# A change to a kernel

A Trainium2 kernel in Tile. Each change is traced through the code before it is run; then its result is given, and at the end why.

## The inputs

From the reference program:

~~~python
D_MODEL = 1024
BATCH = 1
SEQ = 512
DEPTH = 1
DEC_BATCH = 8
DEC_SEQ = 4
PAST_LEN = 4096
PAGE_SIZE = 128
A_WIDTH = D_MODEL // 2
A_HEAD_K = 128
A_HEADS = A_WIDTH // A_HEAD_K
A_HEAD_V = A_WIDTH // A_HEADS
A_CHUNK = 64
B_WIDTH = D_MODEL // 2
B_HEAD = 64
B_HEADS = B_WIDTH // B_HEAD
DECAY_LORA = 64
AAA_LORA = 64
GATE_LORA = 128
D_FF = 4 * D_MODEL
NORM_EPS = 1e-6
HGRN_NORM_EPS = 1e-5
GN_EPS = 64e-5
DECAY_SCALE = 0.6065306597126334
A_COLS = 4 * A_WIDTH
B_COLS = 3 * B_WIDTH + DECAY_LORA + AAA_LORA + GATE_LORA
GATE_COLS = 2 * D_MODEL
IN_COLS = A_COLS + B_COLS + GATE_COLS
kernel_name = "hgrn2_rwkv7_gated_hybrid_step"
_first_inputs = setup_inputs
_narrow_inputs = setup_inputs
~~~

The reference program's inputs, by name, type and shape:

~~~text
x_prompt: float32 [1, 512, 1024]
x_sample: float32 [8, 4, 1024]
state_hgrn: float32 [1, 8, 4, 128, 128]
state_wkv: float32 [1, 8, 8, 64, 64]
state_shift: float32 [1, 8, 1024]
norm_mix_g: float32 [1, 1024]
w_in: float32 [1, 1024, 5888]
mu_shift: float32 [1, 1792]
w_decay0: float32 [1, 512]
w_decay_up: float32 [1, 64, 512]
a0: float32 [1, 512]
w_aaa_up: float32 [1, 64, 512]
w_gate_up: float32 [1, 128, 512]
k_k: float32 [1, 512]
k_a: float32 [1, 512]
r_k: float32 [1, 8, 64]
ln_x_w: float32 [1, 512]
ln_x_b: float32 [1, 512]
lb_logits: float32 [2, 512]
hgrn_norm_w: float32 [1, 512]
w_a_out: float32 [1, 512, 1024]
w_b_out: float32 [1, 512, 1024]
w_out: float32 [1, 1024, 1024]
norm_mlp_g: float32 [1, 1024]
w_up: float32 [1, 1024, 4096]
w_down: float32 [1, 4096, 1024]
norm_final_g: float32 [1024]
~~~

## The kernel

This version passes the check below. Parts that the changes do not touch are left out, as marked.

~~~python
from contextlib import ExitStack
import concourse.bass as bass
import concourse.tile as tile
from concourse import mybir
from concourse._compat import with_exitstack
from concourse.masks import make_identity
F32 = mybir.dt.float32
F32R = mybir.dt.float32r
BF16 = mybir.dt.bfloat16
I32 = mybir.dt.int32
AF = mybir.ActivationFunctionType
ALU = mybir.AluOpType
AX = mybir.AxisListType
D = 1024
SEQ = 512
NB = 8
NT = 4
NSMP = NB * NT
TOK = SEQ + NSMP
COLS = TOK + NB
HALF = TOK // 2
BHALF = COLS // 2
BCUT = 256
A0 = 0
B0 = 2048
G0 = 3840
DSC = 0.6065306597126334
NORM_EPS = 1e-6
HGRN_EPS = 1e-5
GN_EPS = 64e-5
NS_X = 28
NS_Y = 12
NS_O = 12
NS_M = 43
NST = 4
NKEEP = 2
TORD = (1, 0, 3, 2, 4)
STARTUP = "s0 t01 n01 s1 t11 s2 t00 t10 n00 s3 t41 t21 t40 w n10 n11 t20 s4 n21 t30 n20 t31 n30 n40 n41 n31"
WPOS = 1
SQV = (1, 0, 0, 1, 1)
LOP = (1, 1, 1, 1, 1, 0, 1, 1, 1, 0)
PQ, LQ, ZQ, TQ = 0, 0, 1, 0
POOL_LO = 1
PULL = 5
NPB = 9
NPX, NPY = 8, 9
ORDER = """l0 l1 k1 c1 v1 +lo k0 c0 r0 v0 c2 r3 r1 +rw0 v3 q0 =25 f0 i0 i3 g0 +hg0 f1 i1 g1 k3 q1 +hg1 v2 G8 k2 G10
r2 +rw1 +rs =34 i2 g3 q2 G2 G1 f2 f3 =52 q3 G3 =93 G7 g2 +hs +hg3x G13 G4 G11 G15 G9 G12 G5 G6 G14 =56 +hg2 G0"""
def bc(ap, axis, n):
    sh = list(ap.shape)
    sh.insert(axis, n)
    return ap.unsqueeze(axis).to_broadcast(sh)
@with_exitstack
def hybrid_step(ctx: ExitStack, tc: tile.TileContext, i, o):
    nc = tc.nc
    V, A, P, T = nc.vector, nc.scalar, nc.gpsimd, nc.tensor
    DQ = nc.scalar
    QS = nc.sync, nc.scalar, nc.gpsimd
    uid = [0]
    def nm(s):
        uid[0] += 1
        return f"{s}{uid[0]}"
    const = ctx.enter_context(tc.tile_pool(name="const", bufs=1))
    small = ctx.enter_context(tc.tile_pool(name="small", bufs=2))
    pipe = ctx.enter_context(tc.tile_pool(name="pipe", bufs=3))
    dram = ctx.enter_context(tc.tile_pool(name="dram", bufs=1, space=bass.MemoryType.DRAM))
    psd = ctx.enter_context(tc.tile_pool(name="psd", bufs=3, space=bass.MemoryType.PSUM))
    pystack, pxstack = ExitStack(), ExitStack()
    psy = pystack.enter_context(tc.tile_pool(name="psy", bufs=2, space=bass.MemoryType.PSUM))
    pse = pxstack.enter_context(tc.tile_pool(name="pse", bufs=1, space=bass.MemoryType.PSUM))
    psr = pxstack.enter_context(tc.tile_pool(name="psr", bufs=1, space=bass.MemoryType.PSUM))
    op = ctx.enter_context(tc.tile_pool(name="op", bufs=NS_O))
    yp_ = ctx.enter_context(tc.tile_pool(name="yp", bufs=NS_Y))
    hstack = ExitStack()
    hp = hstack.enter_context(tc.tile_pool(name="hp", bufs=1))
    krp = hstack.enter_context(tc.tile_pool(name="krp", bufs=2))
    xp_ = hstack.enter_context(tc.tile_pool(name="xp", bufs=NS_X))
    def S(n, dt=F32, name="s"):
        return xp_.tile([128, 552], dt, tag="x", name=nm(name))[:, 0:n]
    def Y(n, dt=F32, name="y"):
        return yp_.tile([128, 552], dt, tag="y", name=nm(name))[:, 0:n]
    def O(n, dt=F32, name="o"):
        return op.tile([128, 552], dt, tag="o", name=nm(name))[:, 0:n]
    def ph(name="ph"):
        return psd.tile([128, 512], F32, tag="d", name=nm(name))
    def pe(name="pe"):
        return pse.tile([128, 2, 512], F32, tag="e", name=nm(name))
    def pr(name="pr"):
        return psr.tile([128, 512], F32, tag="r", name=nm(name))
    def py(name="py"):
        return psy.tile([128, 512], F32, tag="y", name=nm(name))
    class Lane:
        def __init__(self, S, two, one):
            self.S, self.two, self.one, self.work = S, two, one, []
    turn = [0]
    def one_x(name):
        turn[0] ^= 1
        return pe(name)[:, 0] if turn[0] else pr(name)
    def two_x(name):
        t = pe(name)
        return [t[:, 0], t[:, 1]]
    LX = Lane(S, two_x, one_x)
    LY = Lane(Y, lambda name: [py(name), py(name)], py)
    def mm(out, lhsT, rhs, start=True, stop=True):
        T.matmul(out, lhsT, rhs, start=start, stop=stop)
    def act(out, in_, func=AF.Copy, **kw):
        A.activation(out=out, in_=in_, func=func, **kw)
    def tt(out, a, b, op, eng=None):
        (eng or V).tensor_tensor(out=out, in0=a, in1=b, op=op)
    def stt(out, a, s, b, op0, op1):
        V.scalar_tensor_tensor(out=out, in0=a, scalar=s, in1=b, op0=op0, op1=op1)
    def tsc(out, a, s1, op0, s2=None, op1=ALU.bypass, eng=None):
        (eng or V).tensor_scalar(out=out, in0=a, scalar1=s1, scalar2=s2, op0=op0, op1=op1)
    def rsq(x, scale=None, eps=None):
        n, m = x.shape
        y, t = (small.tile([128, 16], F32, tag=f"rs{e}", name=nm("rs"))[0:n, 0:m] for e in range(2))
        if scale is not None:
            tsc(x, x, scale, ALU.mult, eps, ALU.add)
        tsc(y.bitcast(I32), x.bitcast(I32), 1, ALU.arith_shift_right)
        tsc(y.bitcast(I32), y.bitcast(I32), -1.0, ALU.mult, 1597463007.0, ALU.add)
        for it in range(3):
            tt(t, y, y, ALU.mult)
            stt(t, t, -0.5, x, ALU.mult, ALU.mult)
            stt(x if it == 2 else y, t, 1.5, y, ALU.add, ALU.mult)
    ident = const.tile([128, 128], F32, name="ident")
    make_identity(nc, ident)
    eps_n = const.tile([128, 1], F32, name="eps_n")
# ... lines 128 to 130 left out
    def split(st):
        w = W()
        w.hi = pipe.tile([128, 1024], F32R, tag="whi", name=nm("whi"))
        w.lo = pipe.tile([128, 1024], F32R, tag="wlo", name=nm("wlo"), bufs=2)
        act(w.hi, st)
        tt(w.lo, st, w.hi.bitcast(F32), ALU.subtract)
        return w
    def load8(src, c):
        st = pipe.tile([128, 1024], F32, tag="stage", name=nm("st"), bufs=NST)
        nc.sync.dma_start(out=st.rearrange("p (k c) -> p k c", k=8),
                          in_=src[:, c:c + 128].rearrange("(k p) c -> p k c", p=128))
        return st
    warm = small.tile([128, 1], F32, tag="warm", name="warm", bufs=1)
    act(warm, eps_n, AF.Sqrt)
    xin = {}
    gm_r = Y(128, name="gm_r")[0:8]
    gmix = const.tile([128, 8], F32, name="gmix")
# ... lines 148 to 165 left out
    h_hi = hp.tile([128, 8, COLS], F32R, name="h_hi")
    h_lo = hp.tile([128, 8, COLS], F32R, name="h_lo")
    xt_d = dram.tile([128, 8, TOK], F32, name="xt_d")
    ssx = small.tile([128, 16], F32, tag="ssx", name="ssx", bufs=1)
# ... lines 170 to 182 left out
        act(s_, s_, AF.Sqrt, scale=1.0 / D, bias=eps_n[0:n])
# ... lines 184 to 188 left out
    def transposed(t, e):
        n = 128 if t < 4 else NSMP + NB
        m = 128 if t < 4 else NSMP
        px = ph("pv_px").rearrange("p (k c) -> p k c", c=128)
        for k in range(4):
            T.transpose(px[:, k, 0:n], xin[t][e][0:n, 128 * k:128 * k + 128], ident[0:n, 0:n])
        xTs[t, e] = xT = Y(512, name="xT").rearrange("p (k c) -> p k c", k=4)
        act(xT[:, :, 0:n], px[:, :, 0:n])
        QS[TQ].dma_start(out=xt_d[:, 4 * e:4 * e + 4, 128 * t:128 * t + m], in_=xT[:, :, 0:m])
# ... lines 198 to 219 left out
        def __getattr__(self, name):
            def call(*a, **kw):
                return tc.keep_in_program_order(getattr(P, name)(*a, **kw))
            return call
    late = Late()
    ones = const.tile([128, 128], F32, name="ones")
    I2 = const.tile([128, 64], F32, name="I2")
    msk = const.tile([128, 2, 64], F32, name="msk")
    lmk = const.tile([128, 6, 32], F32, name="lmk")
    smk = const.tile([128, 64], F32, name="smk")
    bmk = const.tile([128, NB], F32, name="bmk")
    hm = const.tile([128, 2], F32, name="hm")
    mneg = const.tile([128, 1], F32, name="mneg")
# ... lines 233 to 280 left out
    rst64 = const.tile([128, SEQ], BF16, name="rst64")
    V.memset(rst64, 1.0)
    V.memset(rst64.rearrange("p (n w) -> p n w", w=64)[:, :, 0:1], 0.0)
    rst128 = const.tile([128, SEQ], BF16, name="rst128")
    V.memset(rst128, 1.0)
    V.memset(rst128.rearrange("p (n w) -> p n w", w=128)[:, :, 0:1], 0.0)
    rst4 = const.tile([128, 128], BF16, name="rst4")
# ... lines 288 to 293 left out
    prm = const.tile([128, nrow], F32, name="prm")
    pofs = {}
    r0 = 0
    for name, n in rows:
        src = i[name]
        if name == "r_k":
            flat = src.rearrange("l (a h) k -> (l a) (h k)", a=4)
        else:
            flat = src.rearrange("l (a k) -> (l a) k", k=128)
        QS[PQ].dma_start(out=prm_r[r0:r0 + n, :], in_=flat)
        pofs[name] = r0
        r0 += n
    pp = pr("pv_pp")
    T.transpose(pp[:, 0:nrow], prm_r, ident[0:nrow, 0:nrow])
# ... lines 308 to 311 left out
    def pv(name, j):
        return prm[:, pofs[name] + j:pofs[name] + j + 1]
    def load4(src, c):
        st = pipe.tile([128, 1024], F32, tag="stage", name=nm("st"), bufs=NST)
        nc.sync.dma_start(out=st.rearrange("p (k c) -> p k c", k=4),
                          in_=src[:, c:c + 256].rearrange("(k p) c -> p k c", p=128))
        return st
    def gemm(ps, w_hi, w_lo, x_hi, x_lo, n, first=True, last=True, late=0):
        K = len(w_hi)
        seq = [(w_hi, x_hi), (w_lo, x_hi), (w_hi, x_lo)]
        order = [(s, k) for s in range(3) for k in range(K - late)]
        order += [(s, k) for k in range(K - late, K) for s in range(3)]
        for s, k in order:
            w, x = seq[s]
            for j in range(2):
                mm(ps[:, j, 0:n], w[k], x[k][:, j * n:(j + 1) * n],
                   start=(first and s == 0 and k == 0), stop=(last and s == 2 and k == K - 1))
    def gemm_h(w_hi, w_lo, x_hi, x_lo, cuts, name):
        K = len(w_hi)
        res = []
        for a, b in zip(cuts, cuts[1:]):
            ps = ph(name)[:, 0:b - a]
            for s, (w, x) in enumerate([(w_hi, x_hi), (w_lo, x_hi), (w_hi, x_lo)]):
                for k in range(K):
                    mm(ps, w[k], x[k][:, a:b], s == 0 and k == 0, s == 2 and k == K - 1)
            res.append(ps)
        return res
    def in_unit(c, cuts=(0, HALF, TOK), w=None):
        w = w or split(load8(i["w_in"][0], c))
        wh = [w.hi[:, 128 * k:128 * k + 128] for k in range(8)]
        wl = [w.lo[:, 128 * k:128 * k + 128] for k in range(8)]
        return gemm_h(wh, wl, [h_hi[:, k] for k in range(8)], [h_lo[:, k] for k in range(8)], cuts, "in_unit_ps")
    def b_unit(jt):
        c = BCUT if jt >= 12 else BHALF
        ps = in_unit(B0 + 128 * jt, (0, c, COLS), pre if jt == 12 else None)
        U = O(552, name="U")
        act(U[:, 0:c], ps[0])
        act(U[:, c:COLS], ps[1])
        d = O(TOK, name="d")
        us, ds = (t_[:, SEQ:TOK].rearrange("p (b t) -> p b t", b=NB) for t_ in (U, d))
        tt(d[:, 1:SEQ], U[:, 0:SEQ - 1], U[:, 1:SEQ], ALU.subtract)
        P.tensor_scalar(out=d[:, 0:1], in0=U[:, 0:1], scalar1=-1.0, scalar2=0.0, op0=ALU.mult, op1=ALU.add)
        tt(ds[:, :, 1:NT], us[:, :, 0:NT - 1], us[:, :, 1:NT], ALU.subtract, P)
        tt(ds[:, :, 0], U[:, TOK:COLS], us[:, :, 0], ALU.subtract, P)
        xm = O(TOK, name="xm")
        stt(xm, d, pv("mu_shift", jt), U[:, 0:TOK], ALU.mult, ALU.add)
        return xm
    lw = S(512, name="lw")
    QS[LQ].dma_start(out=lw, in_=i["w_gate_up"][0])
    gwh, gwl = S(512, F32R, "lwh"), S(512, F32R, "lwl")
    act(gwh, lw)
    tt(gwl, lw, gwh.bitcast(F32), ALU.subtract)
    dwa = []
    for kind in range(2):
# ... lines 366 to 369 left out
        act(w, lw)
        r = slice(64 - 64 * kind, 128 - 64 * kind)
        tt(w[r], lw[r], w[r].bitcast(F32), ALU.subtract)
        dwa.append(w)
    def lora(kind, p):
        ps = pe("lora_ps")[:, :, 0:HALF]
        c = slice(128 * p, 128 * p + 128)
        if kind == 2:
            seq = [(gwh, gd_h), (gwl, gd_h), (gwh, gd_l)]
        else:
            r = slice(64 * kind, 64 * kind + 64)
            seq = [(dwa[kind], wa_h[kind]), (dwa[kind][r], wa_l[r])]
        for s_, (w, x) in enumerate(seq):
            for j in range(2):
                mm(ps[:, j], w[:, c], x[:, j * HALF:(j + 1) * HALF], s_ == 0, s_ == len(seq) - 1)
        return ps
    wa_l, gd_h, gd_l = (S(TOK, F32R, "lx") for _ in range(3))
    wa_h = [S(TOK, F32R, "lx") for _ in range(2)]
    def lora_in(kind):
        x = b_unit(12 + kind)
        if kind:
            act(x, x, AF.Tanh, scale=0.5)
            tsc(x, x, 0.5, ALU.mult, 0.5, ALU.add, eng=P)
            act(gd_h, x)
            tt(gd_l, x, gd_h.bitcast(F32), ALU.subtract)
            return
        act(x[0:64, :], x[0:64, :], AF.Tanh)
        xs = O(TOK, name="xs")
        for h in range(2):
            r, q = slice(64 * h, 64 * h + 64), slice(64 - 64 * h, 128 - 64 * h)
            act(wa_h[h][r], x[r])
            (nc.sync, DQ)[h].dma_start(out=xs[q], in_=x[r])
            act(wa_h[h][q], xs[q])
            tt(wa_l[r], x[r], wa_h[h][r].bitcast(F32), ALU.subtract)
    def h2(ap):
        return ap.rearrange("p (j n) -> p j n", j=2)
    KR, prep, fin = {}, set(), set()
    pcs = small.tile([128, 4, 8], F32, tag="pcs", name="pcs", bufs=1)
    bones = const.tile([128, 128], F32R, name="bones")
    bz = S(128, name="bz")
    P.memset(bz, 0.0)
    for h in range(2):
        P.memset(bz[64 * h:64 * h + 64, 64 * h:64 * h + 64], 1.0)
    act(bones, bz)
    zb_d = [dram.tile([4, 16, 32, 32], F32, name=f"zb_d{g}") for g in range(2)]
    xz_d = [dram.tile([4, 16, 32, 32], F32, name=f"xz_d{g}") for g in range(2)]
    gb_d = dram.tile([128, 4, TOK], F32, name="gb_d")
    bv, zb, Az, Ar, chan, VU, av, BE, yo = ({} for _ in range(9))
    zero = S(512, name="zero")
    P.memset(zero, 0.0)
    for g in range(2):
        QS[ZQ].dma_start(out=xz_d[g].rearrange("k b s t -> (k b s t)").rearrange("(p n) -> p n", p=128), in_=zero)
    gs = const.tile([128, 8, 4, NSMP], F32, name="gs")
    sa_d = dram.tile([128, 2, 2, TOK], F32, name="sa_d")
    def decay_and_a(p, sig, al):
        for e, (x, b) in enumerate(((sig, "w_decay0"), (al, "a0"))):
            act(h2(x), lora(e, p), AF.Tanh, scale=0.5, bias=pv(b, p))
            tsc(x, x, 0.5, ALU.mult, 0.5, ALU.add, eng=P)
    sig, al = {}, {}
    def first_pairs():
        for p in range(4):
            gB = S(TOK, name="gB")
            act(h2(gB), lora(2, p))
            DQ.dma_start(out=gb_d[:, p, :], in_=gB)
            yield
        for p in (0, 1):
            sig[p], al[p] = S(TOK, name="sig"), S(TOK, name="al")
            decay_and_a(p, sig[p], al[p])
            yield
    def later_pairs():
        for p in (2, 3):
            x = [S(TOK, name="sa") for _ in range(2)]
            decay_and_a(p, *x)
            for e in range(2):
                nc.sync.dma_start(out=sa_d[:, p - 2, e, :], in_=x[e])
            yield
    def halves(x):
        hi, lo = S(TOK, F32R, "sxh"), S(TOK, F32R, "sxl")
        act(hi, x)
        tt(lo, x, hi.bitcast(F32), ALU.subtract, P if POOL_LO else V)
        return hi, lo
    def head_sums(hi, lo):
        ps = pe("head_sums_ps")[:, :, 0:HALF]
        for k, y in enumerate((hi, lo)):
            for j in range(2):
                mm(ps[:, j], bones, y[:, j * HALF:(j + 1) * HALF], k == 0, k == 1)
        return ps
    def rw_batch(pairs, xk, xr, xv):
        nrm, sqp = {}, {}
        for p in pairs:
            sq = S(TOK, name="sq")
            act(sq, xk[p], AF.Square, scale=pv("k_k", p))
            sqp[p] = halves(sq)
        yield
        for p in pairs:
            nrm[p] = S(TOK, name="nrm")
            act(h2(nrm[p]), head_sums(*sqp[p]), AF.Sqrt)
        yield
        for p in pairs:
            if p >= 2:
                sig[p], al[p] = S(TOK, name="sig"), S(TOK, name="al")
                for e, x in enumerate((sig[p], al[p])):
                    nc.sync.dma_start(out=x, in_=sa_d[:, p - 2, e, :])
        for q, p in enumerate(pairs):
            tsc(nrm[p], nrm[p], 1e-12, ALU.max)
            V.reciprocal(out=nrm[p], in_=nrm[p])
            kkn = S(TOK, name="kkn")
            stt(kkn, xk[p], pv("k_k", p), nrm[p], ALU.mult, ALU.mult)
            b = S(SEQ, name="b")
            V.tensor_tensor_scan(b, rst64, sig[p][:, 0:SEQ], 0.0, ALU.mult, ALU.add)
            pw = S(520, name="pw").rearrange("p (n w) -> p n w", w=65)
            P.memset(pw[:, :, 0:1], 1.0)
            b8 = b.rearrange("p (n w) -> p n w", w=64)
            act(pw[:, :, 1:65], b8, AF.Exp, scale=-DSC)
            act(b, b, AF.Exp, scale=DSC)
            P.tensor_copy(out=pcs[:, p, :], in_=pw[:, :, 64])
            yield
            kka = S(TOK, name="kka")
            tt(kka, kkn, al[p], ALU.mult)
            tsc(al[p], al[p], -1.0, ALU.add, pv("k_a", p), ALU.mult)
            stt(al[p], al[p], 1.0, xk[p], ALU.add, ALU.mult)
            kp = al[p]
            eb = [S(512, name="eb").rearrange("p (n m w) -> p n m w", n=4, m=2) for _ in range(2)]
            for m, x in enumerate((kp, kka)):
                x8 = x[:, 0:SEQ].rearrange("p (n w) -> p n w", w=64)
                for e in range(2):
                    tt(eb[e][:, :, m], x8[:, 4 * e:4 * e + 4], b8[:, 4 * e:4 * e + 4], ALU.mult)
            yield
            KR[p] = krp.tile([128, 2, 8, 64], F32, tag="kr", name=nm("kr"))
            tt(KR[p][:, 0], kkn[:, 0:SEQ].rearrange("p (n w) -> p n w", w=64), pw[:, :, 0:64], ALU.mult)
            tt(KR[p][:, 1], xr[p][:, 0:SEQ].rearrange("p (n w) -> p n w", w=64), pw[:, :, 1:65], ALU.mult)
            rk = S(TOK, name="rk")
            stt(rk, xr[p], pv("r_k", p), kp, ALU.mult, ALU.mult)
            rk = halves(rk)
            yield
            bv[p] = S(TOK, name="bv")
            tt(h2(bv[p]), head_sums(*rk), h2(xv[p]), ALU.mult)
            for a, src in enumerate((sig[p], kkn, kka, kp, xr[p], xv[p], bv[p])):
                P.tensor_copy(out=gs[:, a, p, :], in_=src[:, SEQ:TOK])
            prep.add(p)
            yield
            for h in range(2):
                Az[p, h], Ar[p, h] = (S(512, name="A").rearrange("p (n w) -> p n w", w=64) for _ in range(2))
            for e in range(2):
                pa = pe("rw_batch_pa")
                for j in range(4):
                    for h in range(2):
                        r = slice(64 * h, 64 * h + 64)
                        mm(pa[:, h, 128 * j:128 * j + 128], eb[e][r, j], KR[p][r, :, 4 * e + j, :])
                p4 = pa.rearrange("p h (j m w) -> p h j m w", j=4, m=2)
                for m, dst in enumerate((Az, Ar)):
                    for h in range(2):
                        tt(dst[p, h][:, 4 * e:4 * e + 4, :], p4[:, h, :, m], bc(msk[:, m, :], 1, 4), ALU.mult)
                yield
            for k in range(4):
# ... lines 525 to 530 left out
            chan[p] = eb
    def swapped(src, dst):
        for n in range(8):
            for h in range(2):
                r = slice(64 * h, 64 * h + 64)
                (mm if h else T.transpose)(dst[r, 64 * n:64 * n + 64], src[r, 64 * n:64 * n + 64], ident[r, r])
    def rw_values(g):
        for j in range(4):
            VU[g, j] = S(512, name="VU").rearrange("p (n e h w) -> p n e h w", n=2, e=2, h=2)
            pt = LX.one("rw_batch_pt")
            for n in range(2):
                for e in range(2):
                    c0 = 64 * (2 * j + n)
                    T.transpose(pt[0:64, 256 * n + 128 * e:256 * n + 128 * e + 128], xv[2 * g + e][:, c0:c0 + 64], ident)
            act(VU[g, j][0:64].rearrange("p n e h w -> p (n e h w)"), pt[0:64])
            if j % 2:
                yield
# ... lines 548 to 566 left out
    def rw_inverse(g):
        bn = small.tile([128, 416], F32, tag="bn", name=nm("bn"), bufs=1)
        x = small.tile([128, 416], F32, tag="xi", name=nm("xi"), bufs=1)
# ... lines 570 to 585 left out
            def blk(t, o, h=h, n=n):
                return (t[:, o:o + 34 * h * n].rearrange("p (b r) -> p b r", r=34 * h)[:, :, 0:16 * h]
                        .rearrange("p b (i c) -> p b i c", c=16)[:, :, :, 0:h])
# ... lines 589 to 606 left out
        P.tensor_copy(out=xr_[64:128], in_=x[64:128, 0:256])
        P.tensor_copy(out=x[0:64, 256:384], in_=x[0:64, 0:128])
# ... lines 609 to 612 left out
        for a_, m_, o_, i0, i1, t0, t1, n in ([(l, bT_, y, 2 * q, 2 * q + 2, 0, 16, 16) for q in range(4)]
                                              + [(y, xT_, xo, 0, 8, 0, 8, 8)]
                                              + [(y, xT_, xo, 4 * q, 4 * q + 4, 8, 16, 16) for q in range(2)]):
# ... lines 616 to 621 left out
        D = Dg[g] = S(512, name="D16").rearrange("p (b t) -> p b t", b=16)
# ... lines 623 to 625 left out
    def rw_solve(p):
        D = Dg[p // 2][:, 8 * (p % 2):8 * (p % 2) + 8, :]
        XT = S(256, name="XT").rearrange("p (b t) -> p b t", b=8)
# ... lines 629 to 634 left out
        py = pr("rw_solve_py")[:, 0:256].rearrange("p (b t) -> p b t", b=8)
# ... lines 636 to 639 left out
        YT = S(256, name="YT").rearrange("p (b t) -> p b t", b=8)
# ... lines 641 to 651 left out
    def rw_chain(g):
# ... lines 653 to 655 left out
        ST = {p: S(512, name="st").rearrange("p (n w) -> p n w", w=64) for p in pairs}
# ... lines 657 to 707 left out
    def gn(y, ng, S):
        s1 = small.tile([128, 8], F32, tag="gs1", name=nm("gs1"))[:, 0:ng]
        V.tensor_reduce(out=s1, in_=y, axis=AX.X, op=ALU.add)
        tsc(s1, s1, -1.0 / 64, ALU.mult)
        tt(y, y, bc(s1, 2, 64), ALU.add)
        sq = S(64 * ng, name="gsq").rearrange("p (g w) -> p g w", g=ng)
        act(sq, y, AF.Square)
        s2 = small.tile([128, 8], F32, tag="gs2", name=nm("gs2"))[:, 0:ng]
        V.tensor_reduce(out=s2, in_=sq, axis=AX.X, op=ALU.add)
        rsq(s2, 1.0 / 64, GN_EPS)
        tt(y, y, bc(s2, 2, 64), ALU.mult)
    ob_d = dram.tile([128, 4, TOK], F32, name="ob_d")
# ... lines 720 to 726 left out
        P.tensor_copy(out=gs[:, 7, p, :], in_=gB[:, SEQ:TOK])
        og = S(SEQ, name="og")
        act(og, pt, AF.Identity, scale=pv("ln_x_w", p), bias=pv("ln_x_b", p))
# ... lines 730 to 735 left out
    def rw_state(L, p):
        ps = L.one("rw_state_ps").rearrange("p (q c) -> p q c", q=4)
        sn = L.S(512, name="sn").rearrange("p (q h k) -> p q h k", q=4, h=2)
        for b in range(2):
            for h in range(2):
                nc.sync.dma_start(out=sn[64 * b:64 * b + 64, :, h, :],
                                  in_=i["state_wkv"][0, b::2, 2 * p + h].rearrange("b v k -> v b k"))
        for q in range(4):
            T.transpose(ps[:, q, :], sn[:, q].rearrange("p h k -> p (h k)"), ident)
        s0T[p] = L.S(512, name="s0T").rearrange("p (b v) -> p b v", b=NB)
        act(s0T[p].rearrange("p b v -> p (b v)"), ps.rearrange("p q c -> p (q c)"))
        yield
# ... lines 748 to 750 left out
        t1, t2, t3, t4, t5 = (L.S(512, name="rs") for _ in range(5))
        bs, bm, pS, og_ = (t1[:, 128 * j:128 * j + 128] for j in range(4))
        kr, be = (t2[:, 256 * j:256 * j + 256].rearrange("p (q m c) -> p q m c", q=4, m=2) for j in range(2))
        ms, bt, uv, zs, u0, un0 = (t[:, 256 * j:256 * j + 256].rearrange("p (q c) -> p q c", q=4)
                                   for t in (t3, t4, t5) for j in range(2))
        V.tensor_tensor_scan(bs, rst4, sig.rearrange("p q c -> p (q c)"), 0.0, ALU.mult, ALU.add)
        tt(bm, bs, sig.rearrange("p q c -> p (q c)"), ALU.subtract)
        act(pS, bs, AF.Exp, scale=-DSC)
        act(bm, bm, AF.Exp, scale=-DSC)
        act(bs, bs, AF.Exp, scale=DSC)
# ... lines 761 to 774 left out
        ps = L.one("rw_sample_ps")[:, 0:256].rearrange("p (q c) -> p q c", q=4)
# ... lines 776 to 780 left out
        for src, dst in ((bd, bt), (vx, uv)):
# ... lines 782 to 858 left out
        def meanwhile():
            yield from rw_values(g)
            for p in pairs:
                yield from rw_tokens(p)
            if g == 0:
                yield from later_pairs()
        more = meanwhile()
        for _ in rw_inverse(g):
# ... lines 867 to 875 left out
    gt_d = dram.tile([16, 128, TOK], F32, name="gt_d")
    def gate_unit(j):
        ps = in_unit(G0 + 128 * j)
        g = O(TOK, name="gt")
        for j_ in range(2):
            act(g[:, j_ * HALF:(j_ + 1) * HALF], ps[j_], AF.Tanh, scale=0.5)
        nc.sync.dma_start(out=gt_d[j], in_=g)
    lbt = small.tile([128, 4, 4], F32, tag="lbt", name="lbt", bufs=1)
# ... lines 884 to 895 left out
    ga = const.tile([128, 5, 4, NSMP], F32, name="ga")
    ss_h = const.tile([128, 4, 4], F32, name="ss_h")
    xq, xk2, xb, xvv, xg = {}, {}, {}, {}, {}
    oa_d = dram.tile([128, 4, TOK], F32, name="oa_d")
    def a_unit(kind, h):
        ps = in_unit(A0 + 512 * kind + 128 * h)
# ... lines 902 to 925 left out
    def decayed(dst, q, k, b, E, h):
        v = lambda a: a.rearrange("p (n e w) -> p n e w", e=2, w=h)
        n = b.shape[1] // (2 * h)
        m = v(b)[:, :, 0, h - 1:h].to_broadcast([128, n, h])
        tt(v(E)[:, :, 0], m, v(b)[:, :, 0], ALU.subtract)
        tt(v(E)[:, :, 1], v(b)[:, :, 1], m, ALU.subtract)
        act(E, E, AF.Exp)
        tt(v(dst)[:, :, 0], v(k)[:, :, 0], v(E)[:, :, 0], ALU.mult)
        tt(v(dst)[:, :, 1], v(q)[:, :, 1], v(E)[:, :, 1], ALU.mult)
    def hg_head(L, h):
# ... lines 936 to 942 left out
        at = L.S(512, name="att").rearrange("p (c t) -> p c t", c=4)
        P.memset(at, 0.0)
        for l, hw in enumerate((16, 8, 4, 2, 1, 0)):
            if hw:
                E = L.S(SEQ, name="E")
                X = L.S(SEQ, name="X")
# ... lines 949 to 969 left out
        for hw, po_ in ((32, p32), (64, p64)):
            E = L.S(SEQ, name="E")
            X = L.S(SEQ, name="X")
# ... lines 973 to 987 left out
        el = small.tile([128, 4], F32, tag="el", name=nm("el"))
        P.tensor_copy(out=el, in_=c4(qh)[:, :, 127])
# ... lines 990 to 994 left out
        for src, dst in ((v, vt), (kh, kt)):
# ... lines 996 to 1003 left out
        st = L.S(512, name="hst").rearrange("p (c t) -> p c t", c=4)
# ... lines 1005 to 1016 left out
        act(y, po, AF.Copy, scale=0.5)
# ... lines 1018 to 1030 left out
    def hg_sample(L):
        q, lf, k, v, g = (ga[:, a].rearrange("p h t -> p (h t)") for a in range(5))
        t1, t2, t3 = (L.S(512, name="hs") for _ in range(3))
        b, E, X, qh = (t1[:, 128 * j:128 * j + 128] for j in range(4))
        kh, tv, y, jk = (t2[:, 128 * j:128 * j + 128] for j in range(4))
        og, at, el = t3[:, 0:128], t3[:, 128:160], t3[:, 160:192]
# ... lines 1037 to 1055 left out
        P.tensor_copy(out=el, in_=qh.rearrange("p (n t) -> p n t", t=NT)[:, :, NT - 1])
# ... lines 1057 to 1059 left out
        for src, dst, lo in ((kh, tk, 1), (v, vs, 2)):
# ... lines 1061 to 1084 left out
        for e in range(2):
# ... lines 1086 to 1094 left out
            for h in range(4):
# ... lines 1096 to 1103 left out
                if h % 2:
                    yield
        act(y, po, AF.Copy, scale=0.5)
        po2 = L.one("hg_sample_po2")[:, 0:128]
        for h in range(4):
            r = slice(32 * h, 32 * h + 32)
            mm(po2[r, :], at[r, :], tv[r, :])
        stt(y, po2, 0.5, y, ALU.mult, ALU.add)
        ss = small.tile([128, 1], F32, tag="sss", name="sss", bufs=1)
        act(jk, y, AF.Square, accum_out=ss)
        rsq(ss, 1.0 / 128, HGRN_EPS)
        tsc(y, y, ss, ALU.mult)
# ... lines 1116 to 1118 left out
        for h in range(4):
            r = slice(32 * h, 32 * h + 32)
            stt(og[:, r], pt[:, r], pv("hgrn_norm_w", h), g[:, r], ALU.mult, ALU.mult)
        DQ.dma_start(out=oa_d[:, :, SEQ:TOK], in_=og.rearrange("p (h t) -> p h t", h=4))
        yield
    def pump1(L):
        while L.work:
            try:
                next(L.work[0])
                return True
            except StopIteration:
                L.work.pop(0)
        return False
    def pump(nx, ny):
        for k in range(max(nx, ny)):
            if k < nx:
                pump1(LX)
            if k < ny:
                pump1(LY)
    def states(L):
        while len(prep) < 4:
            yield
        for p in range(4):
            yield from rw_state(L, p)
        yield from rw_sample(L)
    rate = NPX, NPY
    for tok in ORDER.split():
# ... lines 1146 to 1149 left out
        if c == "+":
            L = LX if n[-1] == "x" or n[:2] == "rw" else LY
            if n[:2] == "rs":
                L.work.append(states(L))
            elif n[:2] == "hs":
                L.work.append(hg_sample(L))
            elif n[:2] == "lo":
                LX.work.append(first_pairs())
            elif n[:2] == "rw":
                L.work.append(rw_all(int(n[2:])))
            else:
                L.work.append(hg_head(L, int(n[2])))
            continue
        n = int(n)
# ... lines 1164 to 1179 left out
    mp = ctx.enter_context(tc.tile_pool(name="mp", bufs=NS_M))
    def M(n, dt=F32, name="t"):
        return mp.tile([128, 552], dt, tag="m", name=nm(name))[:, 0:n]
    def shift_rows():
        x9 = pipe.tile([128, D], F32, tag="stage", name="x9", bufs=NST)
        g9 = pipe.tile([128, D], F32, tag="stage", name="g9", bufs=NST)
# ... lines 1186 to 1188 left out
        jk = pipe.tile([128, D], F32R, tag="whi", name="jk9")
        s9 = small.tile([128, 1], F32, tag="s9", name="s9", bufs=1)
        act(jk[0:9], x9[0:9], AF.Square, accum_out=s9[0:9])
        rsq(s9[0:9], 1.0 / D, NORM_EPS)
        stt(x9[0:9], x9[0:9], s9[0:9], g9[0:9], ALU.mult, ALU.mult)
        DQ.dma_start(out=o["sh_p"][0, 0:1, :], in_=x9[0:1])
        DQ.dma_start(out=o["sh_s"][0], in_=x9[1:9])
    mb, m_hi, m_lo = {}, [], []
    def half_unit(w, x_hi, x_lo, jj):
        return gemm_h([w.hi[:, 256 * k + 128 * jj:256 * k + 128 * jj + 128] for k in range(4)],
                      [w.lo[:, 256 * k + 128 * jj:256 * k + 128 * jj + 128] for k in range(4)],
                      x_hi, x_lo, (0, HALF, TOK), "half_unit_ps")
    def branch(src):
        hi, lo = [], []
        for k in range(4):
            x = O(TOK, name="ox")
            nc.sync.dma_start(out=x, in_=src[:, k, :])
            hi.append(M(TOK, F32R, "oh"))
            lo.append(M(TOK, F32R, "ol"))
            act(hi[k], x)
            tt(lo[k], x, hi[k].bitcast(F32), ALU.subtract)
        return hi, lo
    ob = branch(ob_d)
    for jp in range(4):
        w = split(load4(i["w_b_out"][0], 256 * jp))
        for jj in range(2):
            j = 2 * jp + jj
            gt = O(TOK, name="gtb")
            nc.sync.dma_start(out=gt, in_=gt_d[8 + j])
            ps = half_unit(w, *ob, jj)
            mb[j] = M(TOK, name="mb")
            for e in range(2):
                r = slice(e * HALF, (e + 1) * HALF)
                stt(mb[j][:, r], gt[:, r], 1.0, ps[e], ALU.add, ALU.mult)
            pump(0, NPB)
    while pump1(LY):
        pass
    pystack.close()
    psm = ctx.enter_context(tc.tile_pool(name="psm", bufs=2, space=bass.MemoryType.PSUM))
    pst = ctx.enter_context(tc.tile_pool(name="pst", bufs=1, space=bass.MemoryType.PSUM))
    def pd(name="pd"):
        return psm.tile([128, 2, 512], F32, tag="m", name=nm(name))
    oa = branch(oa_d)
    for jp in range(4):
        w = split(load4(i["w_a_out"][0], 256 * jp))
        for jj in range(2):
            j = 2 * jp + jj
            gt = O(TOK, name="gta")
            nc.sync.dma_start(out=gt, in_=gt_d[j])
            ps = half_unit(w, *oa, jj)
            for e in range(2):
                r = slice(e * HALF, (e + 1) * HALF)
                stt(gt[:, r], gt[:, r], 1.0, ps[e], ALU.add, ALU.mult)
            tt(gt, gt, mb[j], ALU.add)
            m_hi.append(M(TOK, F32R, "mh"))
            m_lo.append(M(TOK, F32R, "ml"))
            act(m_hi[j], gt, AF.Copy, scale=0.5)
            stt(m_lo[j], gt, 0.5, m_hi[j].bitcast(F32), ALU.mult, ALU.subtract)
    shift_rows()
    def full_unit(src, c, x_hi, x_lo, ps=None, first=True, last=True, r0=0, late=0):
        st = load8(src[r0:r0 + 1024], c)
        w = split(st)
        ps = ps if ps is not None else pd()
        gemm(ps, [w.hi[:, 128 * k:128 * k + 128] for k in range(8)], [w.lo[:, 128 * k:128 * k + 128] for k in range(8)],
             x_hi, x_lo, HALF, first, last, late)
        return ps
    x2, xg_hi, xg_lo = [], [], []
    ssq = M(TOK, name="ssq")
    for j in range(8):
        xr2 = M(TOK, name="x2")
        nc.sync.dma_start(out=xr2, in_=xt_d[:, j, :])
        ps = full_unit(i["w_out"][0], 128 * j, m_hi, m_lo, late=2 * (j == 0))[:, :, 0:HALF]
        tt(h2(xr2), h2(xr2), ps, ALU.add)
        x2.append(xr2)
        xg_hi.append(M(TOK, F32R, "xgh"))
        xg_lo.append(M(TOK, F32R, "xgl"))
        act(xg_hi[j], xr2, AF.Copy, scale=pv("norm_mlp_g", j))
        stt(xg_lo[j], xr2, pv("norm_mlp_g", j), xg_hi[j].bitcast(F32), ALU.mult, ALU.subtract)
        if j == 0:
            act(ssq, xr2, AF.Square)
        else:
            sq = M(TOK, name="sq2")
            act(sq, xr2, AF.Square)
            tt(ssq, ssq, sq, ALU.add)
    rsb = M(TOK, name="rsb")
    def row_scale():
        st = small.tile([128, 5], F32, tag="st", name="st", bufs=1)
        V.memset(st, 1.0)
        pss = ph("full_unit_pss")
        for t in range(5):
            n = 128 if t < 4 else NSMP
            mm(pss[0:n, t:t + 1], ssq[:, 128 * t:128 * t + n], ones[:, 0:1])
        tsc(st[:, 0:4], pss[:, 0:4], 1.0 / D, ALU.mult, NORM_EPS, ALU.add)
        tsc(st[0:NSMP, 4:5], pss[0:NSMP, 4:5], 1.0 / D, ALU.mult, NORM_EPS, ALU.add)
        rsq(st)
        for t in range(5):
            n = 128 if t < 4 else NSMP
            if t in (0, 4):
                pb = ph("full_unit_pss")
            T.transpose(pb[:, 128 * (t % 4):128 * (t % 4) + n], st[0:n, t:t + 1].to_broadcast([n, 128]), ident[0:n, 0:n])
            if t >= 3:
                act(rsb[:, 512 * (t - 3):512 + 32 * (t - 3)], pb[:, 0:512 - 480 * (t - 3)])
    gF = []
    ssf = small.tile([128, 8], F32, tag="ssf", name="ssf", bufs=1)
    ssp = small.tile([128, 4, 8], F32, tag="ssp", name="ssp", bufs=1)
    sss = small.tile([128, 4], F32, tag="sss2", name="sss2", bufs=1)
    yt, ys, pss_ = {}, [], []
    def finish(e, j):
        if not gF:
            for k in range(2):
                gF.append(Y(512, name="gF"))
                nc.sync.dma_start(out=gF[k], in_=i["norm_final_g"].unsqueeze(0)[:, 512 * k:512 * k + 512]
                                  .to_broadcast([128, 512]))
        if e and j % 4 == 0:
            pss_.append(ph("fin_s"))
        pt = pst.tile([128, 512], F32, tag="t", name=nm("fin_t"))[:, 0:256]
        for t in range(2):
            c = 256 * e + 128 * t
            T.transpose(pt[:, 128 * t:128 * t + 128], x2[j][:, c:c + 128], ident)
        if e:
            T.transpose(pss_[-1][0:NSMP, 128 * (j % 4):128 * (j % 4) + 128], x2[j][:, SEQ:TOK], ident)
        g = gF[j // 4]
        if j % 2 == 0:
            yt[e, j // 2] = Y(512, name="yt").rearrange("p (t c) -> p t c", t=2)
        jk = M(256, name="jk")
        for t in range(2):
            act(jk[:, 128 * t:128 * t + 128], pt[:, 128 * t:128 * t + 128], AF.Square,
                accum_out=ssp[:, 2 * e + t, j:j + 1])
        tt(yt[e, j // 2][:, :, 128 * (j % 2):128 * (j % 2) + 128], pt.rearrange("p (t c) -> p t c", t=2),
           bc(g[:, 128 * (j % 4):128 * (j % 4) + 128], 1, 2), ALU.mult)
        if e and j % 4 == 0:
            ys.append(M(512, name="ys"))
        if e and j % 2:
            k, c = j // 4, slice(128 * (j % 4) - 128, 128 * (j % 4) + 128)
            jk = M(256, name="jk")
            act(jk[0:NSMP], pss_[k][0:NSMP, c], AF.Square, accum_out=sss[0:NSMP, j // 2:j // 2 + 1])
            tt(ys[k][0:NSMP, c], pss_[k][0:NSMP, c], g[0:NSMP, c], ALU.mult)
    def final(e):
        f = ssf[:, 4 + 2 * e:6 + 2 * e]
        V.tensor_reduce(out=f, in_=ssp[:, 2 * e:2 * e + 2], axis=AX.X, op=ALU.add)
        act(f, f, AF.Sqrt, scale=1.0 / D, bias=eps_n)
        V.reciprocal(out=f, in_=f)
        if e:
            f1 = ssf[0:NSMP, 0:1]
            V.tensor_reduce(out=f1, in_=sss[0:NSMP], axis=AX.X, op=ALU.add)
            act(f1, f1, AF.Sqrt, scale=1.0 / D, bias=eps_n[0:NSMP])
            V.reciprocal(out=f1, in_=f1)
        def scaled(k, t, eng):
            y = yt[e, k][:, t]
            if eng is A:
                act(y, y, AF.Copy, scale=f[:, t:t + 1])
            else:
                tsc(y, y, f[:, t:t + 1], ALU.mult)
        def put(k, q):
            q.dma_start(out=o["y_p"][0, 256 * e:256 * e + 256, 256 * k:256 * k + 256]
                        .rearrange("(t p) c -> p t c", p=128), in_=yt[e, k])
        for t in range(2):
            scaled(0, t, V)
            scaled(1, t, A)
        put(0, nc.sync)
        for t in range(2):
            scaled(2, t, V)
            scaled(3, t, (A, V)[t])
        put(2, nc.sync)
        put(3, nc.sync)
        if e:
            for k in range(2):
                if k:
                    act(ys[k][0:NSMP], ys[k][0:NSMP], AF.Copy, scale=f1)
                else:
                    tsc(ys[k][0:NSMP], ys[k][0:NSMP], f1, ALU.mult, 1.0, ALU.mult, eng=P)
                (nc.sync, nc.scalar)[k].dma_start(out=o["y_s"].rearrange("b t d -> (b t) d")[:, 512 * k:512 * k + 512],
                                                  in_=ys[k][0:NSMP])
        put(1, nc.scalar)
    for e in range(2):
        hd_hi, hd_lo = [], []
        for f in range(16):
            ps = full_unit(i["w_up"][0], 2048 * e + 128 * f, xg_hi, xg_lo,
                           late=2 * (e == 0 and f == 0))[:, :, 0:HALF]
            if e == 0 and f == 0:
                row_scale()
            r = Y(TOK, name="r")
            for b in range(2):
                stt(r[:, HALF * b:HALF * b + HALF], ps[:, b], 0.0, rsb[:, HALF * b:HALF * b + HALF], ALU.max, ALU.mult)
            act(r, r, AF.Square)
            for c, hd in enumerate((hd_hi, hd_lo)):
                slot = M if f < 9 else O if 2 * f + c < 18 + NS_O else Y
                hd.append(slot(TOK, F32R, "hd"))
            act(hd_hi[f], r)
            tt(hd_lo[f], r, hd_hi[f].bitcast(F32), ALU.subtract)
        for j in range(8):
            ps = pd("full_unit_ps")
            for kb in range(2 - e):
                full_unit(i["w_down"][0], 128 * j, hd_hi[8 * kb:8 * kb + 8], hd_lo[8 * kb:8 * kb + 8], ps,
                          kb == 0, kb == 1 - e, 2048 * e + 1024 * kb)
            for b in range(2):
                r = slice(HALF * b, HALF * b + HALF)
                tt(x2[j][:, r], x2[j][:, r], ps[:, b, 0:HALF], ALU.add)
    wd = []
    for j in range(8):
        st = load8(i["w_down"][0, 3072:4096], 128 * j)
        if j < 8 - NKEEP:
            w = []
            for k in range(2):
                hi, lo = M(512, F32R, "wkh"), M(512, F32R, "wkl")
                c = slice(512 * k, 512 * k + 512)
                act(hi, st[:, c])
                tt(lo, st[:, c], hi.bitcast(F32), ALU.subtract)
                w.append((hi, lo))
            wd.append([[w[k // 4][q][:, 128 * (k % 4):128 * (k % 4) + 128] for k in range(8)] for q in range(2)])
        else:
            w = split(st)
            wd.append([[v[:, 128 * k:128 * k + 128] for k in range(8)] for v in (w.hi, w.lo)])
    for e in range(2):
        r = slice(256 * e, 256 + 288 * e)
        for j in range(8):
            ps = ph("full_unit_ps")[:, 0:256 + 32 * e]
            hi, lo = wd[j]
            for s, (w, x) in enumerate(((hi, hd_hi), (lo, hd_hi), (hi, hd_lo))):
                for k in range(8):
                    mm(ps, w[k], x[8 + k][:, r], s == 0 and k == 0, s == 2 and k == 7)
            if e or j:
                finish(*((e, j - 1) if j else (0, 7)))
            if e and not j:
                final(0)
            tt(x2[j][:, r], x2[j][:, r], ps, ALU.add)
    finish(1, 7)
    final(1)
_INS = ['x_prompt', 'x_sample', 'state_hgrn', 'state_wkv', 'state_shift', 'norm_mix_g', 'w_in', 'mu_shift',
        'w_decay0', 'w_decay_up', 'a0', 'w_aaa_up', 'w_gate_up', 'k_k', 'k_a', 'r_k', 'ln_x_w', 'ln_x_b',
        'lb_logits', 'hgrn_norm_w', 'w_a_out', 'w_b_out', 'w_out', 'norm_mlp_g', 'w_up', 'w_down', 'norm_final_g']
_OUTS = [('y_p', (1, 512, 1024)), ('y_s', (8, 4, 1024)), ('hg_p', (1, 1, 4, 128, 128)), ('wkv_p', (1, 1, 8, 64, 64)),
         ('sh_p', (1, 1, 1024)), ('hg_s', (1, 8, 4, 128, 128)), ('wkv_s', (1, 8, 8, 64, 64)), ('sh_s', (1, 8, 1024))]
def kernel(**inputs):
    import numpy as _np
    import concourse.bacc as _bacc
    import concourse.tile as _tile
    from concourse import mybir as _mybir
    from concourse.bass_utils import run_bass_kernel_spmd as _run
    nc = _bacc.Bacc("TRN2", target_bir_lowering=False, num_devices=1)
    arrays, ins, outs = {}, {}, {}
    for name in _INS:
        a = _np.ascontiguousarray(inputs[name])
        arrays[f"in_{name}_dram"] = a
        ins[name] = nc.dram_tensor(f"in_{name}_dram", a.shape, _mybir.dt.from_np(a.dtype), kind="ExternalInput").ap()
    for j, (name, shape) in enumerate(_OUTS):
        outs[name] = nc.dram_tensor(f"out_{j}_dram", shape, _mybir.dt.float32, kind="ExternalOutput").ap()
# ... lines 1436 to 1440 left out
~~~

## The check

Each version is built for the chip and then run in the instruction-level simulator with its race detector on. The run must end, and the outputs must be finite and agree with the reference within bounds. A version can fail by a data race, a semaphore race, a deadlock, NaN or inf, wrong values, a read of memory that it has not written, or a refusal by the build. The simulator fills memory that was never written with NaN and refuses most reads of bytes that still belong to an earlier tile. Tile gives a tile its slot at its first write; tiles of one tag take their slots in the order in which the code first writes them, while other ready work may be reordered; a deadlock over slots is found when the kernel is built.

## Change 1, to the kernel above

~~~diff
--- before.py
+++ after.py
@@ -31,7 +31,8 @@
 NS_X = 28
 NS_Y = 12
 NS_O = 12
-NS_M = 43
+NS_M = 41
+NS_L = 1
 NST = 4
 NKEEP = 2
 TORD = (1, 0, 3, 2, 4)
@@ -419,7 +420,7 @@
     P.memset(zero, 0.0)
     for g in range(2):
         QS[ZQ].dma_start(out=xz_d[g].rearrange("k b s t -> (k b s t)").rearrange("(p n) -> p n", p=128), in_=zero)
-    gs = const.tile([128, 8, 4, NSMP], F32, name="gs")
+    gs = hp.tile([128, 8, 4, NSMP], F32, name="gs")
     sa_d = dram.tile([128, 2, 2, TOK], F32, name="sa_d")
     def decay_and_a(p, sig, al):
         for e, (x, b) in enumerate(((sig, "w_decay0"), (al, "a0"))):
@@ -1225,6 +1226,7 @@
         pass
     pystack.close()
     psm = ctx.enter_context(tc.tile_pool(name="psm", bufs=2, space=bass.MemoryType.PSUM))
+    sp = ctx.enter_context(tc.tile_pool(name="sp", bufs=1))
     pst = ctx.enter_context(tc.tile_pool(name="pst", bufs=1, space=bass.MemoryType.PSUM))
     def pd(name="pd"):
         return psm.tile([128, 2, 512], F32, tag="m", name=nm(name))
@@ -1360,30 +1362,143 @@
                 (nc.sync, nc.scalar)[k].dma_start(out=o["y_s"].rearrange("b t d -> (b t) d")[:, 512 * k:512 * k + 512],
                                                   in_=ys[k][0:NSMP])
         put(1, nc.scalar)
-    for e in range(2):
-        hd_hi, hd_lo = [], []
-        for f in range(16):
-            ps = full_unit(i["w_up"][0], 2048 * e + 128 * f, xg_hi, xg_lo,
-                           late=2 * (e == 0 and f == 0))[:, :, 0:HALF]
-            if e == 0 and f == 0:
-                row_scale()
-            r = Y(TOK, name="r")
-            for b in range(2):
-                stt(r[:, HALF * b:HALF * b + HALF], ps[:, b], 0.0, rsb[:, HALF * b:HALF * b + HALF], ALU.max, ALU.mult)
-            act(r, r, AF.Square)
-            for c, hd in enumerate((hd_hi, hd_lo)):
-                slot = M if f < 9 else O if 2 * f + c < 18 + NS_O else Y
-                hd.append(slot(TOK, F32R, "hd"))
-            act(hd_hi[f], r)
-            tt(hd_lo[f], r, hd_hi[f].bitcast(F32), ALU.subtract)
-        for j in range(8):
-            ps = pd("full_unit_ps")
-            for kb in range(2 - e):
-                full_unit(i["w_down"][0], 128 * j, hd_hi[8 * kb:8 * kb + 8], hd_lo[8 * kb:8 * kb + 8], ps,
-                          kb == 0, kb == 1 - e, 2048 * e + 1024 * kb)
-            for b in range(2):
-                r = slice(HALF * b, HALF * b + HALF)
-                tt(x2[j][:, r], x2[j][:, r], ps[:, b, 0:HALF], ALU.add)
+    lh, rh = slice(0, HALF), slice(HALF, TOK)
+    slots = {}
+    def hd(c):
+        n = slots[c] = slots.get(c, -1) + 1
+        if c == 3:
+            return (M if n < 2 else O if n < 2 + NS_O else Y)(TOK, F32R, "hd")
+        return (O if n < NS_O else M if n < NS_O + 10 else Y)(TOK, F32R, "hd")
+    def parts(c, v):
+        hi, lo = hd(c), hd(c)
+        act(hi, v)
+        tt(lo, v, hi.bitcast(F32), ALU.subtract)
+        return hi, lo
+    def up_unit(c, f):
+        ps = full_unit(i["w_up"][0], 1024 * c + 128 * f, xg_hi, xg_lo,
+                       late=2 * (c == 0 and f == 0))[:, :, 0:HALF]
+        if c == 0 and f == 0:
+            row_scale()
+        r = Y(TOK, name="r")
+        for b in range(2):
+            stt(r[:, HALF * b:HALF * b + HALF], ps[:, b], 0.0, rsb[:, HALF * b:HALF * b + HALF], ALU.max, ALU.mult)
+        return r
+    def even(r):
+        bt, t23 = Y(TOK, name="bt"), Y(TOK, name="t23")
+        act(bt[:, lh], r[:, lh], AF.Square)
+        act(t23[:, rh], r[:, rh], AF.Square)
+        tt(bt[:, rh], t23[:, rh], bt[:, lh], ALU.subtract)
+        return bt, t23
+    def odd(c, k, r, bt, t23, p0, H):
+        b2 = Y(TOK, name="b2")
+        act(b2, r, AF.Square)
+        tt(t23[:, rh], b2[:, rh], t23[:, rh], ALU.subtract)
+        tt(t23[:, lh], b2[:, rh], bt[:, rh], ALU.subtract)
+        p2 = parts(c, b2)
+        t4 = Y(HALF, name="t4")
+        tt(t4, t23[:, lh], b2[:, lh], ALU.subtract)
+        p3 = parts(c, t23)
+        if k % 2 == 0:
+            H[:] = [hd(c), hd(c)]
+        q = (lh, rh)[k % 2]
+        act(H[0][:, q], t4)
+        tt(H[1][:, q], t4, H[0][:, q].bitcast(F32), ALU.subtract)
+        cut = lambda p, h: [v[:, h] for v in p]
+        return {1: cut(p0, lh), 5: cut(p0, rh), 2: cut(p2, lh), 3: cut(p2, rh), 6: cut(p3, lh), 7: cut(p3, rh),
+                4: cut(H, q)}
+    acc = [[M(TOK, name="acc") for _ in range(2)] for _ in range(4)]
+    def down_weights(c, jp):
+        src = i["w_down"][0][1024 * c:1024 * c + 1024].rearrange("(k h p) c -> p h k c", h=2, p=128)
+        t = []
+        for h in (1, 0):
+            st = pipe.tile([128, 1024], F32, tag="stage", name=nm("st"), bufs=NST)
+            for r in range(2):
+                nc.sync.dma_start(out=st[:, 512 * r:512 * r + 512].rearrange("p (k c) -> p k c", k=4),
+                                  in_=src[:, h, :, 256 * jp + 128 * r:256 * jp + 128 * r + 128])
+            t.append(st)
+        t2, t1 = t
+        w2 = W()
+        w2.hi = pipe.tile([128, 1024], F32R, tag="whi", name=nm("whi"))
+        w2.lo = sp.tile([128, 1024], F32R, tag="slo", name=nm("slo"), bufs=NS_L)
+        act(w2.hi, t2)
+        act(w2.lo, w2.hi.bitcast(F32), AF.Copy, scale=-1.0)
+        P.dma_start(out=w2.lo, in_=t2, accum_op=ALU.add)
+        sx = sp.tile([128, 1024], F32, tag="sx", name=nm("sx"))
+        u, v = slice(0, 512), slice(512, 1024)
+        tt(sx[:, v], t1[:, u], t1[:, v], ALU.subtract)
+        tt(t1[:, v], t1[:, v], t2[:, v], ALU.add)
+        w1 = split(t1)
+        tt(sx[:, u], t1[:, v], t1[:, u], ALU.subtract)
+        w3 = split(sx)
+        s4 = t1[:, u]
+        tt(s4, t2[:, u], sx[:, u], ALU.subtract)
+        w4 = W()
+        w4.hi = pipe.tile([128, 1024], F32R, tag="whi", name=nm("whi"))[:, u]
+        w4.lo = pipe.tile([128, 1024], F32R, tag="wlo", name=nm("wlo"), bufs=2)[:, u]
+        act(w4.hi, s4)
+        tt(w4.lo, s4, w4.hi.bitcast(F32), ALU.subtract)
+        cut = lambda w, a: [[x[:, a + 128 * k:a + 128 * k + 128] for k in range(4)] for x in (w.hi, w.lo)]
+        return {1: cut(w1, 0), 5: cut(w1, 512), 6: cut(w3, 0), 7: cut(w3, 512), 2: cut(w2, 0), 4: cut(w2, 512),
+                3: cut(w4, 0)}
+    def down(c, ops, jp):
+        w = down_weights(c, jp)
+        def product(m, ps, first):
+            seq = {0: ((0, 0), (0, 1), (1, 0)), 1: ((1, 0), (0, 0), (0, 1))}[first]
+            n = 0
+            order = [(s, k) for s in seq for k in range(3)] + [(s, 3) for s in seq] if jp == 0 else \
+                [(s, k) for s in seq for k in range(4)]
+            for (a, b), k in order:
+                mm(ps, w[m][a][k], ops[k][m][b], n == 0, n == 11)
+                n += 1
+        for q, (m0, m1) in enumerate(((1, 5), (6, 7))):
+            ps = pd("full_unit_ps")[:, :, 0:HALF]
+            product(m0, ps[:, 0], 0)
+            product(m1, ps[:, 1], 0)
+            if c:
+                tt(h2(acc[jp][q]), h2(acc[jp][q]), ps, ALU.add)
+            else:
+                act(h2(acc[jp][q]), ps)
+        xa, xb = x2[2 * jp], x2[2 * jp + 1]
+        p4, ps = ph("full_unit_ps")[:, 0:HALF], pd("full_unit_ps")[:, :, 0:HALF]
+        product(2, ps[:, 0], 0)
+        product(4, p4, 1)
+        tt(xb[:, lh], xb[:, lh], p4, ALU.subtract)
+        product(3, ps[:, 1], 0)
+        tt(h2(xa), h2(xa), ps, ALU.add)
+    def combine(jp):
+        xa, xb = x2[2 * jp], x2[2 * jp + 1]
+        a, b = acc[jp]
+        tt(xa, xa, a, ALU.add)
+        tt(b[:, lh], b[:, lh], a[:, lh], ALU.add)
+        tt(b[:, rh], b[:, rh], b[:, lh], ALU.add)
+        tt(xa[:, rh], xa[:, rh], b[:, lh], ALU.add)
+        tt(h2(xb), h2(xb), bc(b[:, rh], 1, 2), ALU.add)
+        tt(xb[:, rh], xb[:, rh], a[:, rh], ALU.add)
+    hd_hi, hd_lo = [], []
+    def plain(r):
+        act(r, r, AF.Square)
+        hi, lo = parts(3, r)
+        hd_hi.append(hi)
+        hd_lo.append(lo)
+    r0 = None
+    for c in range(3):
+        ops, H = [], []
+        for f in range(8):
+            if f % 2 == 0:
+                bt, t23 = r0 if f == 0 and c else even(up_unit(c, f))
+                p0 = parts(c, bt)
+            else:
+                ops.append(odd(c, f // 2, up_unit(c, f), bt, t23, p0, H))
+        r0 = up_unit(c + 1, 0)
+        if c < 2:
+            r0 = even(r0)
+        for jp in range(4):
+            down(c, ops, jp)
+    plain(r0)
+    for f in range(1, 8):
+        plain(up_unit(3, f))
+        if f < 5:
+            combine(f - 1)
     wd = []
     for j in range(8):
         st = load8(i["w_down"][0, 3072:4096], 128 * j)
@@ -1406,7 +1521,7 @@
             hi, lo = wd[j]
             for s, (w, x) in enumerate(((hi, hd_hi), (lo, hd_hi), (hi, hd_lo))):
                 for k in range(8):
-                    mm(ps, w[k], x[8 + k][:, r], s == 0 and k == 0, s == 2 and k == 7)
+                    mm(ps, w[k], x[k][:, r], s == 0 and k == 0, s == 2 and k == 7)
             if e or j:
                 finish(*((e, j - 1) if j else (0, 7)))
             if e and not j:
~~~

### Trace

1. The diff, hunk by hunk.
- Constants: `NS_M` goes from 43 to 41 and `NS_L = 1` is new. This sizes pool `mp`, tag "m", 552 fp32 per slot.
- `gs` moves from `const` to `hp`, 8·4·32·4 = 4096 bytes per partition.
- A new SBUF pool `sp` is opened between `psm` and `pst`; it holds tags "slo" and "sx".
- The MLP loop is replaced by `hd`, `parts`, `up_unit`, `even`, `odd`, `acc`, `down_weights`, `down`, `combine`, `plain` and a driver over three chunks plus one plain chunk. Tags used: m, o, y, whi, wlo, stage, slo, sx; PSUM d and m.
- The tail reads `x[k]` instead of `x[8 + k]`.

2. Space, in bytes per partition. While `hp` is open, `const` loses 4096 and `hp` gains 4096, so nothing changes. Later, `mp` loses 2·552·4 = 4416, `const` loses 4096, and `sp` adds 4096 + 4096 = 8192. The net is −320, so the layout that fitted still fits. PSUM is unchanged: `psd` 3 + `psm` 2·2 + `pst` 1 = 8 banks.

3. Is `gs` read after `hp` closes? The sample path feeds the sample columns of `ob_d`, and `ob = branch(ob_d)` reads `src[:, k, :]` in full, before any printed late `pump(0, NPB)`. So that work must have been emitted by the end of the left-out lines up to 1179. The close of `hstack` is in those lines, as is most of `rw_sample`, so their exact order cannot be seen. No fault is shown here.

4. The w_out loop against 41 slots. At j = 7, before `xgh`, the live tiles are 16 `m_hi`/`m_lo`, `ssq`, 7·3 = 21 of x2/xgh/xgl, `sq2` of j = 6 and the new `xr2`, which is 40. `xgh[7]` needs `ps`, whose matmuls are the last readers of all 16 m tiles, so 16 slots return before it. This closes.

5. Fixed M population during the MLP: `x2` 8, `xg_hi` 8, `xg_lo` 8 and `rsb` 1 make 25; `ssq` ends in `row_scale`. As a check on the old code, `M if f < 9` takes 18 tiles, and 25 + 18 = 43, exactly the old `NS_M`. The counting is therefore right.

6. Tiles of `hd` per chunk c < 3. Each even f takes 2 (`p0`); each odd f takes 4 (`p2`, `p3`), plus 2 for `H` when k is even. By number n:
- f0: 0,1. f1: p2 2,3; p3 4,5; H 6,7.
- f2: 8,9. f3: p2 10,11; p3 12,13.
- f4: 14,15. f5: p2 16,17; p3 18,19; H 20,21.
- f6: 22,23. f7: 24 to 27.
The rule `O if n < NS_O else M if n < NS_O + 10 else Y` puts 0–11 in O, 12–21 in M (ten tiles) and 22–27 in Y (six).

7. Chunk 0 against M. After the up units, 25 + 10 = 35 are live. `acc` gets slots at its first write, `act(h2(acc[jp][q]), ps)`: 37 after jp = 0, 39 after jp = 1, 41 after jp = 2. Does jp = 3 stall at `acc[3][0]`, the 42nd? Products 1 and 5 precede that write and are the last readers of the `p0` tiles. Numbers 14 and 15 are `p0` tiles in M, so two slots return. Products 6 and 7 then free the `p3` tiles 12, 13, 18, 19 before `acc[3][1]`. Chunk 0 closes, with exactly zero slack after jp = 2.

8. Chunk 1 against M. All chunk 0 hd tiles end with down(0), but the 8 `acc` tiles stay live: c = 1 does `tt(h2(acc[jp][q]), h2(acc[jp][q]), ps, ALU.add)` and `combine` reads them in the plain chunk. Standing population is 25 + 8 = 33, leaving 41 − 33 = 8. The chunk needs ten. Numbers 12–19 (f3 p3, f4 p0, f5 p2 and p3) take the 8. Number 20 is `H[0]`, first written by `act(H[0][:, q], t4)` in f5, and finds none.

9. Can any M slot return before that write? `x2` is used to the end. `xg_hi`, `xg_lo` and `rsb` are read by `up_unit` up to `up_unit(3, 7)`. `acc` waits for `combine`, after down(2). Chunk 1 hd tiles 12–19 are read by every jp of down(1), whose last reads are at jp = 3, and every product 4 there reads `ops[k][4]`, which for k = 2 is `H` itself. Product 1 at jp = 0 also needs k = 3, made in f6 after the blocked writes in code order. Even with products 1 and 5 reordered ahead, `p0` frees only after jp = 3, behind product 4 of jp = 0 to 2 on the in-order matmul stream. The cycle is: H waits for a slot, the slot waits for down(1), down(1) waits for H. The Trainium skill does say that matmuls start and complete in program order (TensorE page), so jp = 3 cannot overtake.

10. The Y pool. In chunk 0 at f7, six hd tiles plus `bt`, `t23`, `b2` and `t4` make at most 10 of 12, since `r` ends at `act(b2, r, ...)`. The next `r`, `bt` and `t23` make 9. This fits.

11. `P.dma_start(out=w2.lo, in_=t2, accum_op=ALU.add)`: accumulation and a float32r destination are both software-descriptor features by the skill's DMA page, and gpsimd issues it. Tile orders it after the `act` that writes −hi, and before the matmuls. The page warns about other accesses to the same bytes in flight; the tracked dependencies on `w2.lo` cover that.

12. The tail `x[k]`: `hd_hi` now holds 8 entries from chunk 3, rows 3072–4095, so the index matches `wd`. In chunk 3, `hd` takes 2 M, 12 O and 2 Y, which is legal.

13. Weighing: nothing printed shows an operand refusal or an overflow of space. The M shortage, 33 + 10 = 43 against 41, does not depend on schedule and is met when slots are assigned in chunk 1. The forecast is a slot deadlock found at build.

Verdict before the run: it deadlocks (chance of passing: 4 in 100).

### Result

The version deadlocked.

~~~text
DeadlockException: Deadlock detected!
Tile hd1296_9275 (needed by I-9277, InstActivation from kernel.py::108) is waiting for a slot of tag 'm' of pool 'mp' (bufs=41); all of that tag's slots are held by acc1077_7764, acc1078_7765, acc1079_7766, acc1080_7767, acc1081_7768, acc1082_7769, acc1083_7770, acc1084_7771, hd1274_9130, hd1275_9131, hd1283_9199, hd1284_9200, hd1291_9265, hd1292_9266, hd1294_9271, hd1295_9272, rsb1076_7760, x21013_7242, x21020_7305, x21028_7370, x21036_7435, x21044_7500, x21052_7565, x21060_7630, x21068_7695, xgh1018_7300, xgh1025_7363, xgh1033_7428, xgh1041_7493, xgh1049_7558, xgh1057_7623, xgh1065_7688, xgh [cut]
Tile hd1385_9963 (needed by I-9965, InstActivation from kernel.py::108) is waiting for a slot of tag 'o' of pool 'op' (bufs=12); all of that tag's slots are held by hd1241_8915, hd1242_8916, hd1249_8981, hd1250_8982, hd1252_8987, hd1253_8988, hd1254_8991, hd1255_8992, hd1263_9058, hd1264_9059, hd1271_9124, hd1272_9125.
Tile slo1343_9610 (needed by I-9612, InstActivation from kernel.py::108) is waiting for a slot of tag 'slo' of pool 'sp' (bufs=1); all of that tag's slots are held by slo1328_9490.
Tile whi1357_9729 (needed by I-9731, InstActivation from kernel.py::108) is waiting for a slot of tag 'whi' of pool 'pipe' (bufs=3); all of that tag's slots are held by whi1327_9489, whi1342_9609, whi1349_9627.
Tile st1371_9846 (needed by I-9847, InstDMACopy from kernel.py::1416) is waiting for a slot of tag 'stage' of pool 'pipe' (bufs=4); all of that tag's slots are held by st1340_9603, st1355_9723, st1356_9726, st1370_9843.
If the tiles on a line above must be live at the same time, raise bufs= for their tag or give some of them another tag.
  line 1551, in kernel: with _tile.TileContext(nc) as tc:
~~~

## Trying a fix

Steps 8 and 9 found this fault: hd1296 is number 20, `H[0]`; hd1274 through hd1295 are the eight numbers 12–19, beside eight acc tiles and 25 standing ones, the list being cut. The repair must leave M eight hd tiles; Y takes the other two.

~~~diff
--- before.py
+++ after.py
@@ -1369,5 +1369,5 @@
         if c == 3:
             return (M if n < 2 else O if n < 2 + NS_O else Y)(TOK, F32R, "hd")
-        return (O if n < NS_O else M if n < NS_O + 10 else Y)(TOK, F32R, "hd")
+        return (O if n < NS_O else M if n < NS_O + 8 else Y)(TOK, F32R, "hd")
     def parts(c, v):
         hi, lo = hd(c), hd(c)
~~~

M needs 25 + 8 + 8 = 41, exactly its slots, and no pool grows. Y now holds numbers 20–27. In f7 the peak is eight hd tiles with `t23`, `b2` and `t4`, 11 of 12, since `bt` has ended; the next `r`, `bt` and `t23` also make 11. The waits on tags o, slo, whi and stage should clear with down(1). The accumulating DMA and numerical bounds, not yet exercised, remain the risk. Chance of passing: 77 in 100.

The patched version passed the check.

The run confirms that eight M tiles in each of chunks 0 to 2 remove the slot cycle, and the accumulating DMA and the numerical bounds passed with it; the patched version was not run on a chip. The patch cures the fault and gives up no part of the change, only two spare Y slots. "The repair must leave M eight hd tiles" is too strong: by the count, `NS_M` at 43 would also supply the slots, though whether its 4416 more bytes per partition would fit is not shown.

## Why change 1 failed

The deciding rule is the one stated with the check: tiles of one tag are first written in code order, and a cycle over slots is found when the kernel is built. Before the change, `mp` held exactly its 43 tiles in the MLP, and no `acc` tile stayed live from one trip of the loop to the next. Chunk 0 still fits: its first six `acc` tiles take the six free slots, and some of its own hd tiles leave before the last two arrive.

On a chip. The build stops while the instructions are being ordered, so no program exists and nothing reaches a chip.

The trace in hindsight. The forecast of a slot deadlock was right. Steps 8 and 9 decided it, naming the very tile, `H[0]` in f5, and the eight M tiles before it.

The end of step 9 is false in its reason. Matmuls complete in program order on the chip, but Tile may reorder ready matmuls before that order is fixed. The message shows it did: of the 'whi' tiles of jp 0 and jp 1 in `down(1)`, only `whi1327`, `whi1342` and `whi1349` are still held, so products 1, 5, 6 and 7 of jp 1 had passed the blocked product 4 of jp 0. What keeps jp 3 back is the weight slots that the blocked products hold.

The message bears out step 7: all eight `acc` tiles hold slots, so chunk 0 got through at 41. Step 3 rested on left-out lines; the patched version, in which `gs` stays in `hp`, settles that doubt for the simulator only. Its pass also bears out step 11 on the accumulating DMA there.

To carry over. When a change gives a tag accumulators that outlive a loop trip, count the second trip with them included, since the first trip may fit exactly. Then ask whether any slot can return before the first write that lacks one.
